# A change to a kernel

A Trainium2 kernel in raw Bass. Each change is traced through the code before it is run; then its result is given, and at the end why.

## The inputs

From the reference program:

~~~python
D_MODEL = 1024
BATCH = 1
SEQ = 512
DEPTH = 1
NSA_HEADS = 8
NSA_KV_GROUPS = 2
NSA_HEAD_DIM = 64
CMP_LEN = 32
CMP_STRIDE = 16
CMP_HIDDEN = 256
SEL_BLOCK = 64
SEL_TOPK = 16
WINDOW = 512
MLA_HEADS = 8
MLA_NOPE = 64
MLA_ROPE = 32
MLA_V = 64
MLA_Q_RANK = 384
MLA_KV_RANK = 256
ROPE_THETA = 10000.0
D_FF = 4 * D_MODEL
Q_BLOCK = 128
EPS = 1e-6
FORCE_BONUS = 1000.0
NSA_HG = NSA_HEADS // NSA_KV_GROUPS
NSA_Q_DIM = NSA_HEADS * NSA_HEAD_DIM
NSA_KV_DIM = NSA_KV_GROUPS * NSA_HEAD_DIM
IN_SPLITS = (NSA_Q_DIM, NSA_KV_DIM, NSA_KV_DIM, NSA_KV_DIM, NSA_KV_DIM, NSA_KV_DIM, NSA_KV_DIM,
             3 * NSA_HEADS, MLA_Q_RANK, MLA_KV_RANK, MLA_ROPE, D_MODEL, D_MODEL)
IN_DIM = sum(IN_SPLITS)
CHUNK = 64
HEAD_SIZE = 64
D_RWKV = D_MODEL
N_RWKV_HEADS = D_RWKV // HEAD_SIZE
D_CONV = D_MODEL
CONV_WIDTH = 31
D_DECAY_LORA = 64
D_AAA_LORA = 64
D_GATE_LORA = 128
D_FF_2 = 4 * D_MODEL
N_BRANCHES = 2
RMS_EPS = 1e-6
LN_EPS = 1e-5
GN_EPS = 64e-5
DECAY_OFFSET = 0.5
def setup_inputs(seed=0):
    out = dict(first_inputs(seed))
    for name, value in second_inputs(seed + 1).items():
        if name != "x":
            out[name + "_2"] = value
    return out
def setup_inputs(seed=0):
    import zlib
    import numpy as np
    out = dict(_drawn_inputs(seed))
    spreads = {}
    factors = {'b_ada': 2.791,
     'g_mix': 4.188,
     'pe_ck': 8.0,
     'pe_cv': 5.324,
     'g_cq': 8.0,
     'g_ckv': 7.805,
     'b_gate_2': 3.369,
     'aaa_a0_2': 3.689,
     'k_k_2': 28.258,
     'ln_x_g_2': 3.965,
     'ln_x_b_2': 8.0,
     'conv_b_2': 4.483,
     'conv_ln_g_2': 3.225,
     'conv_ln_b_2': 8.0,
     'norm_ff_g_2': 3.212}
    for name, (base, spread) in spreads.items():
        noise = np.random.default_rng([zlib.crc32(name.encode()), seed]).standard_normal(out[name].shape)
        drawn = base * np.exp(spread * noise) if base else spread * noise
        out[name] = __import__('jax').numpy.asarray(drawn.astype(out[name].dtype))
    for name, factor in factors.items():
        out[name] = (out[name] * factor).astype(out[name].dtype)
    return out
~~~

## The kernel

This version passes the check below. Parts that the changes do not touch are left out, as marked.

~~~python
from contextlib import ExitStack
import numpy as np
import concourse.bass as bass
from concourse import mybir
F32 = mybir.dt.float32
F32R = mybir.dt.float32r
ACT = mybir.ActivationFunctionType
ALU = mybir.AluOpType
AXIS = mybir.AxisListType.X
P = 128
S = 512
D = 1024
KT = D // P
TT = S // P
# ... lines 15 to 18 left out
CL, CS, CHID = 32, 16, 256
NC = S // CS - CL // CS + 1
# ... lines 21 to 27 left out
RH, RN = 16, 64
CH = 64
NCK = S // CH
LEVELS = 5
# ... lines 32 to 37 left out
NRAW, NHL = 4, 2
# ... lines 39 to 46 left out
    at, n = {}, 0
    for name, w in names:
        at[name] = n
        n += w
    return at, n
VEC, NVEC = vec_columns()
# ... lines 53 to 136 left out
        for lv in range(1, LEVELS + 1):
# ... lines 138 to 165 left out
def raw_slots():
    slot, turn, before = [], [], []
    latest, rest, cks = {}, 0, 0
    for b, (_, what) in enumerate(BLOCKS):
# ... lines 170 to 173 left out
        else:
            n, rest = (rest + 1) % NRAW, rest + 1
# ... lines 176 to 196 left out
PROBS = {tag: TOGETHER[tag] * (lag_t + 1) for tag, (lag_t, _) in LAGS.items()}
TURNED = {tag: TOGETHER[tag] * (lag_o - lag_t + 1) for tag, (lag_t, lag_o) in LAGS.items()}
def attention_steps(tag):
    n, (lag_t, lag_o) = TOGETHER[tag], LAGS[tag]
    steps = len(UNITS[tag]) // n
    both = lambda i: list(range(n * i, n * i + n))
    for i in range(steps + lag_o):
        for kind, at, first in ((("CS", -3, 0), ("CN", -2, 1), ("CT", -1, 2), ("CO", 1, 3)) if tag == "nsa" else ()):
# ... lines 205 to 230 left out
def bank_order():
    out = [("ss", "mix"), ("rb", "mix"), ("mods",)] + AHEAD
    for f in FRONT:
# ... lines 234 to 236 left out
        elif f[0] not in ("bkv", "root"):
            out.append(("rb", f[1]) if f[0] == "norm" else f)
# ... lines 239 to 249 left out
    for f in rwkv_order():
        if f[0] == "part" and f[3] == KT:
            out.append(f[1])
# ... lines 253 to 256 left out
        elif f[0] in IN_BANKS:
            out.append(f)
# ... lines 259 to 267 left out
    bank, turn, used, at = {}, {}, [0] * NBANK, [0] * 6
# ... lines 269 to 285 left out
        bank[name], turn[name] = b, used[b]
# ... lines 287 to 304 left out
SUM_OF = {"mix": 0, "mlp": 0, "final": 0, "mix2": 1, "conv": 0, "ff2": 1, "final2": 0}
# ... lines 306 to 320 left out
def block1_constants():
# ... lines 322 to 327 left out
    t = np.arange(S).reshape(TT, P).T[:, :, None]
# ... lines 329 to 335 left out
    cos, sin = np.cos(ang).T.astype(f), np.sin(ang).T.astype(f)
    rope = np.zeros((P, S), f)
    rope[64:96] = np.concatenate([cos, cos])
    rope[96:128] = np.concatenate([-sin, sin])
    return {"eye_ones": np.concatenate([np.eye(P, dtype=f), np.ones((P, P), f), over], 1), "alibi": alibi,
            "cmpb": cmpb.reshape(P, TT * NC), "causal": causal, "rope": rope}
def rwkv_constants():
    i, t = np.arange(P)[:, None], np.arange(P)[None, :]
# ... lines 344 to 354 stand in the diff
def build_program(nc, io):
    x_in, vec_in, w_in, out = io["x"], io["vec"], io["w"], io["out"]
    ctx = ExitStack()
    with ctx:
        def sb(name, shape, dt=F32, at=ctx):
            return at.enter_context(nc.sbuf_tensor(name, shape, dt))
        def sem(name):
            return ctx.enter_context(nc.semaphore(name))
# ... lines 363 to 365 left out
        eye, ones = eye_ones[:, 0:P], eye_ones[:, P:2 * P]
# ... lines 367 to 378 left out
        psum = ctx.enter_context(nc.psum_tensor("psum", [P, 8, S], F32))
# ... lines 380 to 437 left out
        with ExitStack() as at:
# ... lines 439 to 442 left out
            def both(name, cols):
                return [work(f"{name}{hh}", cols)[:, :].rearrange("p (t n) -> p t n", t=TT) for hh in range(2)]
# ... lines 445 to 452 left out
            ewall = work("ewall", NCK * (CH + 1))[:, :].rearrange("p (c n) -> p c n", c=NCK)
            ew, ewp = ewall[:, :, 1:], ewall[:, :, 0:CH]
# ... lines 455 to 458 left out
            gate = work("gate", 2 * S)[:, :].rearrange("p (i s) -> p i s", i=2)
            wc = work("wc", 2 * NCK)[:, :].rearrange("p (i c) -> p i c", i=2)
            ao = work("ao", 2 * S)[:, :].rearrange("p (k s) -> p k s", k=2)
# ... lines 462 to 468 stand in the diff
            rp = work("rp", S)
            pts = work("pts", NCK * RN)[:, :].rearrange("p (c n) -> p c n", c=NCK)
            qs = work("qs", NCK * RN)[:, :].rearrange("p (c n) -> p c n", c=NCK)
# ... lines 472 to 475 left out
            sg_in = work("sg_in", GATES_IN * S)[:, :].rearrange("p (m s) -> p m s", m=GATES_IN)
            su = work("su", RN)
        usig, og, tf = tmp[:, 0, :], tmp[:, 1, :], tmp[:, 2, :]
# ... lines 479 to 485 stand in the diff
                aof = sb("aof", [P, KT, S], F32, before)
            coh = sb("coh", [P, 2, KT, S], F32R, at)
            aoh = sb("aoh", [P, 2, KT, S], F32R, at)
# ... lines 489 to 517 left out
        lora_scaled, lh_ready = sem("lora_scaled"), sem("lh_ready")
        lw_loaded = [sem(f"lw_loaded{i}") for i in range(2)]
        pool_f = sem("pool_f")
        mu_ready = sem("mu_ready")
# ... lines 522 to 527 stand in the diff
        ao_put, ao_back = [sem(f"ao_put{i}") for i in range(2)], sem("ao_back")
        gnsq_ready, gnroot_done, ao_done = sem("gnsq_ready"), sem("gnroot_done"), sem("ao_done")
        conv_done, cen_ready, convn_ready = sem("conv_done"), sem("cen_ready"), sem("convn_ready")
# ... lines 531 to 533 left out
        def bank(name):
            return psum[:, BANK[name], :]
        def wait_filled(eng, name):
            eng.wait_ge(filled, FILL[name] + 1)
        def wait_emptied(eng, name):
            eng.wait_ge(emptied[BANK[name]], TURN[name] + 1)
        def emptied_by(ins, name):
            ins.then_inc(emptied[BANK[name]], 1)
        def roots(name):
            if name == "both":
# ... lines 544 to 569 left out
        def _(sp):
            first = VEC["g_cq"]
            sp.dma_start(eye_ones[:, :], io["eye_ones"]).then_inc(const_loaded["eye_ones"], 16)
            for i in range(KT // 2):
                sp.dma_start(x[:, 2 * i:2 * i + 2, :].rearrange("p k s -> p (k s)"), x_in[:, 2 * i * S:2 * i * S + 2 * S]).then_inc(x_loaded[i], 16)
                if i == 2:
                    sp.dma_start(vec[:, 0:first], vec_in[:, 0:first]).then_inc(vec_loaded, 16)
            for b, (kind, what) in enumerate(BLOCKS):
# ... lines 578 to 592 left out
                if what == ("mod", KT - 1, 1):
                    sp.dma_start(vec[:, first:], vec_in[:, first:]).then_inc(vec_rest_loaded, 16)
                    for n, t in (("rope", rope), ("causal", causal), ("cmpb", cmpb), ("alibi", alibi)):
                        dst = {"cmpb": "p a b -> p (a b)"}.get(n)
                        sp.dma_start(t.rearrange(dst) if dst else t[:, :], io[n]).then_inc(const_loaded[n], 16)
# ... lines 598 to 602 left out
        def _(pool):
            low = [0]
            def weights_ahead(n):
                while low[0] <= min(n, len(SPLITS) - 1):
                    s = low[0]
                    pool.wait_ge(hi_done, s + 1)
                    for c in (slice(0, D // 2), slice(D // 2, D)):
# ... lines 610 to 652 left out
            psteps = 0
            for f in rwkv_order():
# ... lines 655 to 660 left out
                elif kind == "kk":
# ... lines 662 to 667 left out
                    pool.tensor_tensor(cw[:, :].rearrange("p (c n) -> p c n", c=NCK), kh[:, :].rearrange("p (c n) -> p c n", c=NCK),
                                       ew[:, :, CH - 1:CH].to_broadcast([P, NCK, CH]), ALU.mult).then_inc(pool_f, 1)
                elif kind == "at":
# ... lines 671 to 678 left out
                    pool.tensor_tensor(sw[:, :].rearrange("p (c n) -> p c n", c=NCK), bh[:, :].rearrange("p (c n) -> p c n", c=NCK),
                                       ew[:, :, CH - 1:CH].to_broadcast([P, NCK, CH]), ALU.mult).then_inc(pool_f, 1)
# ... lines 681 to 687 left out
                                       rkv[:, 0, :].rearrange("p (t c n) -> p t c n", t=TT, c=2),
                                       ew.rearrange("p (t c) n -> p t c n", t=TT), ALU.mult).then_inc(pool_f, 1)
                elif kind == "iy0" and f[2] == 1:
# ... lines 691 to 701 stand in the diff
            fills = [0]
            def begin(name):
                assert FILL[name] == fills[0], (name, BANK_ORDER[fills[0]])
# ... lines 705 to 709 left out
            def three(dst, w, wcols, a, k, first, last, a_moving=True):
                wh, wl = hi_weight(w)[:, wcols], lo_weight(w)[:, wcols]
                h_, l_ = a[:, 0, k], a[:, 1, k]
                if a_moving:
                    pe.matmul(dst, wh, h_, start=first, stop=False)
                    pe.matmul(dst, wh, l_, start=False, stop=False)
                    return pe.matmul(dst, wl, h_, start=False, stop=last)
                pe.matmul(dst, h_, wh, start=first, stop=False)
                pe.matmul(dst, l_, wh, start=False, stop=False)
                return pe.matmul(dst, h_, wl, start=False, stop=last)
            def product(name, what, a, kts, col0=0, event=None):
# ... lines 721 to 724 left out
                for i, k in enumerate(kts):
# ... lines 726 to 729 left out
                    mm = three(bank(name), place(s), slice(col0 + i * P, col0 + i * P + P), a, k, i == 0, i == len(kts) - 1)
# ... lines 731 to 737 left out
            def product_pair(names, a, event, lag=2):
# ... lines 739 to 741 left out
                for i in range(KT + lag):
                    if i < KT:
                        pe.wait_ge(hl_ready, EVENT[event + (i,)] + 1)
                    for name, k in zip(names, (i, i - lag)):
                        if 0 <= k < KT:
                            mm = three(bank(name), place(SPLIT_AT[name]), slice(k * P, k * P + P), a, k, k == 0, k == KT - 1)
# ... lines 748 to 767 left out
            def sum_total(name):
# ... lines 769 to 773 left out
                for i, src in enumerate(sources):
                    for t in range(TT):
                        mm = pe.matmul(bank(("ss", name))[:, t:t + 1], src[:, t * P:t * P + P], ones[:, 0:1],
                                       start=(i, t) == (0, 0), stop=i == len(sources) - 1, skip_group_check=True)
                mm.then_inc(filled, 1)
            def spread(name, norm=None, cols=None):
                begin(("rb", name))
                pe.wait_ge(rs_ready, [n for n, _ in NORMS].index(norm or name) + 1)
                for t in range(TT):
                    mm = pe.matmul(bank(("rb", name))[:, t * P:t * P + P], roots(cols or name)[:, t:t + 1].to_broadcast([P, P]), eye, start=True, stop=True)
                mm.then_inc(filled, 1)
            def attention(tag, units, at):
                base = {"nsa": 0, "mla": len(NSA_UNITS)}[tag]
                probs, turned, scores, values = at
                for kind, us in attention_steps(tag):
                    if kind == "CN":
                        continue
                    if kind == "CS":
# ... lines 792 to 795 left out
                        for qt in range(TT):
                            for i in range(2):
                                rows, g = slice(64 * i, 64 * i + 64), 2 * us // HG
# ... lines 799 to 927 left out
            for f in FRONT:
                kind = f[0]
                if kind == "z":
                    product(f, f, ah, range(KT))
# ... lines 932 to 937 left out
                elif kind == "vt":
                    begin(f)
                    wait_emptied(pe, ("z", (7, 9)[f[1]]))
                    for t in range(TT):
                        mm = pe.transpose(bank(f)[:, t * P:t * P + P], vT[:, f[1], t * P:t * P + P], eye)
                    mm.then_inc(filled, 1)
                elif kind == "gt":
                    begin(f)
                    wait_emptied(pe, ("z", 10))
                    for t in range(TT):
                        mm = pe.transpose(bank(f)[:, t * 32:t * 32 + 32], gT[:, t * P:t * P + P], eye[0:32, 0:32])
# ... lines 949 to 963 left out
            def nsa_scores(h, qt, br):
                rows = slice(64 * (h % 2), 64 * (h % 2) + 64)
# ... lines 966 to 976 left out
            for h in range(MH):
                product(("uq", h), ("uq", h // 2), cqh, range(3), (h % 2) * 3 * P, event=("cq",) if h == 0 else None)
            for i in range(MH // 2):
                product(("uk", i), ("uk",), cqh, range(3, 5), i * 2 * P, event=("ckv",) if i == 0 else None)
            s = SPLIT_AT[("uv",)]
            pe.wait_ge(lo_done, 2 * s + 2)
            for t in range(TT):
                begin(("uv", t))
                for k in range(2):
                    mm = three(bank(("uv", t)), place(s), slice(k * S, k * S + S), cqh[:, :, :, t * P:t * P + P], 3 + k,
# ... lines 987 to 1000 left out
            for m in range(16):
                product(("gate", m), ("gate", m), ah, range(KT))
# ... lines 1003 to 1005 left out
            for m in range(KT):
                product(("on", m), ("nm", m), oh, range(4))
                product(("om", m), ("nm", m), oh, range(4, 8), col0=4 * P)
                if m == 0:
                    ada(4)
            for m in range(KT):
                product(("wo", m), ("wo", m), yh, range(KT), event=("y",) if m == 0 else None)
            sum_total("mlp")
            spread("mlp")
            def mlp(n, first, last):
                for half, c in mlp_order():
                    for m in range(KT):
                        if half == 1 and n == 2 and c == 0 and m <= EARLY:
                            if m == EARLY:
                                product(("fc1", n, c, m), ("fc1", n, c, m), ah, range(KT), event=first)
                        elif half == 1 and (c, m) == (0, 0):
                            product_pair([("fc1", n, c, 0), ("fc1", n, c, 1)], ah, first)
                        elif half == 1 and (n, c, m) != (1, 0, 1):
                            product(("fc1", n, c, m), ("fc1", n, c, m), ah, range(KT))
# ... lines 1025 to 1027 left out
                            continue
                        else:
                            product(("fc2", n, c, m), ("fc2", n, c, m), hidden[c % 2], range(KT), event=("hid", n, c) if m == 0 else None)
                for name in last:
# ... lines 1032 to 1037 stand in the diff
                    what, k0, k1 = f[1:]
                    n = SPLIT_AT[what]
                    if k0 == 0:
                        pe.wait_ge(lo_done, 2 * n + 1)
                        free(what)
                    for k in range(k0, k1):
# ... lines 1044 to 1049 left out
                        mm = three(bank(what), place(n), slice(k * P, k * P + P), ah, k, k == 0, k == KT - 1)
# ... lines 1051 to 1058 left out
                elif kind == "spreads":
                    spread("final")
                    spread("mix2", cols="both")
# ... lines 1062 to 1067 left out
                if kind in ("lw2", "la2", "lg2"):
                    pe.wait_ge(lw_loaded[j % 2], 16 * (j // 2 + 1))
                    pe.wait_ge(lh_ready, 3 if kind == "lg2" else 2)
                    rows, cols, i = {"lw2": (slice(0, LORA), slice(0, P), 0), "la2": (slice(LORA, P), slice(0, P), 0),
                                     "lg2": (slice(0, P), slice(P, 2 * P), 1)}[kind]
# ... lines 1073 to 1077 left out
                elif kind in ("kkb", "gnb"):
                    src = nrt if kind == "kkb" else gnt
                    pe.wait_ge(nrm_ready if kind == "kkb" else gnr_ready, j + 1)
                    for t in range(TT):
                        for hh in range(2):
                            mm = pe.matmul(b[RN * hh:RN * hh + RN, t * P:t * P + P],
                                           src[:, 2 * t + hh:2 * t + hh + 1].to_broadcast([P, RN]), eye, start=True, stop=True)
# ... lines 1085 to 1087 left out
                elif kind == "tok":
# ... lines 1089 to 1093 left out
                    for t in range(TT):
                        cols = slice(t * P, t * P + P)
                        src = (arow[:, t, 0, :], sw[:, cols], cw[:, cols], rkv[:, 2, cols])[i]
                        mm = pe.transpose(b[:, cols], src, eye)
                elif kind in ("mb", "mk"):
                    hh = f[2]
                    rows = slice(RN * hh, RN * hh + RN)
                    src = bh if kind == "mb" else kh
                    pe.wait_ge(at_ready, j + 1)
                    pe.wait_ge(pool_f, POOL_F * j + 6)
                    for t, own in own_chunks:
                        mm = pe.matmul(b[own, t * P:t * P + P], src[rows, t * P + own.start:t * P + own.stop],
                                       arow[rows, t, :, own], start=True, stop=True)
                elif kind == "inv":
                    hh, lv = f[2], f[3]
                    if lv == 0:
# ... lines 1110 to 1118 stand in the diff
                    wait_emptied(pe, ("tok", j, 3))
                    for t, own in own_chunks:
                        mm = pe.matmul(b[own, t * RN:t * RN + RN], ka[hh][own, t, :], vtk[own, t, hh * RN:hh * RN + RN], start=True, stop=True)
# ... lines 1122 to 1137 stand in the diff
                                       start=True, stop=True)
                elif kind == "rr":
                    for hh in range(2):
# ... lines 1141 to 1166 left out
                elif kind in ("pt", "qq"):
                    rows = slice(CH * f[2], CH * f[2] + CH)
                    for t in range(TT):
                        dst = [b[RN * hh:RN * hh + RN, t * RN:t * RN + RN] for hh in range(2)]
                        of = [slice(RN * hh, RN * hh + RN) for hh in range(2)]
                        for hh in range(2):
                            if kind == "pt":
                                mm = pe.matmul(dst[hh], tav[rows, t, 0, hh, :], btok[rows, t, of[hh]], start=True, stop=True)
                            else:
                                pe.matmul(dst[hh], btok[rows, t, of[hh]], tav[rows, t, 1, hh, :], start=True, stop=False)
                                mm = pe.matmul(dst[hh], ktok[rows, t, of[hh]], vtk[rows, t, of[hh]], start=False, stop=True)
                elif kind == "st":
# ... lines 1179 to 1185 left out
                    for hh in range(2):
                        rows = slice(RN * hh, RN * hh + RN)
                        mm = pe.matmul(b[rows, 0:RN], pts[rows, c, :], state(c)[rows, :], start=True, stop=True)
                elif kind == "ost":
                    wait_emptied(pe, ("st", j, NCK - 2))
                    wait_emptied(pe, ("rr", j))
                    for c in range(1, NCK):
                        for hh in range(2):
                            rows, cols = slice(RN * hh, RN * hh + RN), slice(c * CH, c * CH + CH)
# ... lines 1195 to 1212 left out
            for m in range(KT):
                product(("pr", m), ("pr", m), aoh, range(KT))
# ... lines 1215 to 1218 left out
            for m in range(KT):
                product(("pc", m), ("pc", m), coh, range(KT), event=("conv",) if m == 0 else None)
            for m in range(KT):
                product(("wo2", m), ("wo2", m), ah, range(KT), event=("y2",) if m == 0 else None)
            for m in range(EARLY):
# ... lines 1224 to 1226 left out
                for k in range(KT):
# ... lines 1228 to 1233 left out
                    mm = three(bank(what), place(SPLIT_AT[what]), slice(k * P, k * P + P), hidden[1], k, k == 0, k == KT - 1)
# ... lines 1235 to 1240 left out
        def _(act):
            split = [0]
            def weights_ahead(n):
                while split[0] <= min(n, len(SPLITS) - 1):
# ... lines 1245 to 1251 left out
                    act.activation(hi_weight(place(s)), raw_of(SPLITS[s]), ACT.Copy).then_inc(hi_done, 1)
                    split[0] += 1
            def squares(name, src, wait):
# ... lines 1255 to 1257 left out
            def square(name, k, src, scale=1.0):
                if name in SUM_OF and k == 0:
                    dst = sq_sum[:, SUM_OF[name], :]
# ... lines 1261 to 1263 left out
                else:
                    n = SQ_SLOT[name, k]
                    dst = sq[:, n % 2, :]
# ... lines 1267 to 1275 left out
                act.activation(dst, src, ACT.Square, scale=scale).then_inc(sq_ready, 1)
# ... lines 1277 to 1279 left out
            def high(event, dst, bias=0.0):
                n = EVENT[event]
                act.wait_ge(pre_split, n + 1)
                act.activation(dst, tmp[:, n % NTMP, :], ACT.Identity, bias=bias).then_inc(hi_ready, 1)
            def empty(name, dst, src=None, **kw):
                wait_filled(act, name)
                emptied_by(act.activation(dst, bank(name) if src is None else src, kw.pop("func", ACT.Copy), **kw), name)
# ... lines 1287 to 1293 left out
            for m in range(KT):
# ... lines 1295 to 1304 left out
                act.activation(tmp[:, n % NTMP, :], spread_x[m], ACT.Identity, bias=mod[:, m:m + 1], scale=modg[:, m:m + 1]).then_inc(pre_split, 1)
# ... lines 1306 to 1308 left out
            for f in AHEAD + FRONT:
# ... lines 1310 to 1337 left out
                elif m in (4, 5):
                    wait_filled(act, f)
                    for g in range(G):
                        rows = slice(64 * g, 64 * g + 64)
                        act.activation(kcd[0:64, m - 4, g, :], z[rows, :], ACT.Copy).then_inc(act_step, 1)
# ... lines 1343 to 1346 left out
                elif m in (6, 8):
                    wait_filled(act, f)
                    dst = ksd if m == 6 else kwd
# ... lines 1350 to 1364 left out
            def attention(tag, units, probs, turned, st):
                base = {"nsa": 0, "mla": len(NSA_UNITS)}[tag]
                per_pair = 2 * TT * (2 if tag == "nsa" else 1)
                for kind, u in attention_order(tag):
                    if kind == "CS":
                        act.wait_ge(cneg_ready, u + 1)
                        for i in range(2):
                            act.activation(cp[:, i, :, :], cp[:, i, :, :], ACT.Exp, scale=SLOPES[2 * u + i]).then_inc(cexp_done, 1)
# ... lines 1373 to 1386 left out
                    elif kind == "S":
# ... lines 1388 to 1390 left out
                        act.activation(probs[:, u % PROBS[tag], 0:w], probs[:, u % PROBS[tag], 0:w], ACT.Exp, bias=st[:, u % PROBS[tag], 0:1],
                                       scale=-1.0, accum_out=st[:, u % PROBS[tag], 1:2]).then_inc(exp_done, 1)
# ... lines 1393 to 1397 left out
                    elif (u + 1) % per_pair == 0:
                        act.wait_ge(o_done, base + u + 1)
                        pair = u // per_pair + (H // 2 if tag == "mla" else 0)
                        act.activation(oh[:, 0, pair, :], psum[:, obank(pair), :], ACT.Copy).then_inc(o_hi, 1)
            attention("nsa", NSA_UNITS, sm, turned_nsa, stat)
            for h in range(MH):
                weights_ahead(SPLIT_AT["uq", h // 2] + 1)
                wait_filled(act, ("uq", h))
                act.activation(qcat[0:NOPE, h, :], bank(("uq", h))[0:NOPE, :], ACT.Copy, scale=-DQK ** -0.5).then_inc(nope_done, 1)
# ... lines 1407 to 1459 left out
            def final_squares(k):
# ... lines 1461 to 1465 left out
                square("mix2", k, x[:, k, :], scale=vcol("g_final", k))
# ... lines 1467 to 1479 left out
            for f in rwkv_order():
                kind, j = f[0], f[1]
                if kind == "part":
# ... lines 1483 to 1487 left out
                    if what[0] == "rkv":
# ... lines 1489 to 1493 left out
                        act.activation(rkvp[:, RKV_SLOT[i], 1:S + 1], bank(what), ACT.Copy, scale=vcol("mu_rkv_2", 8 * i + j)).then_inc(mu_ready, 1)
                    elif what[0] == "glu":
# ... lines 1496 to 1498 left out
                        empty(what, usig, func=ACT.Sigmoid)
                    else:
                        empty(what, merge_gate(what[1]), func=ACT.Sigmoid, bias=vcol("b_gate_2", what[1]))
                elif kind == "gput":
                    act.wait_ge(factor_done, 3)
                    empty(("glu", 0, 1), usig, func=ACT.Sigmoid)
# ... lines 1505 to 1507 left out
                elif kind == "factor":
# ... lines 1509 to 1512 left out
                    act.activation(rkvp[:, RKV_SLOT[j], 1:S + 1], bank(("rkv", 0, j)), ACT.Copy, scale=vcol("mu_rkv_2", 8 * j)).then_inc(mu_ready, 1)
# ... lines 1514 to 1516 left out
                elif kind == "hidden":
                    wait_emptied(act, ("lora", j, 0))
                    pre = (btok, ktok)[j].rearrange("p t n -> p (t n)")
                    if j == 0:
                        act.activation(lh[0:LORA, 0, :], pre[0:LORA, :], ACT.Tanh).then_inc(lh_ready, 1)
                        act.activation(lh[LORA:P, 0, :], pre[LORA:P, :], ACT.Copy).then_inc(lh_ready, 1)
                    else:
                        act.activation(lh[:, 1, :], pre, ACT.Sigmoid).then_inc(lh_ready, 1)
                elif kind == "lw2":
                    if j:
                        wait_filled(act, ("tok", j - 1, 1))
                    empty(f, sw[:, :], func=ACT.Sigmoid, bias=vcol("decay_w0_2", j))
                elif kind == "la2":
                    if j:
                        act.wait_ge(pool_f, POOL_F * (j - 1) + 4)
                    empty(f, rate[:, :], func=ACT.Sigmoid, bias=vcol("aaa_a0_2", j))
                elif kind == "lg2":
                    if j >= 2:
                        act.wait_ge(ao_done, j - 1)
                    empty(f, gate[:, j % 2, :])
                    if j + 2 < KT:
                        act.dma_start(lwt[:, j % 2, :], io["lw"][j + 2]).then_inc(lw_loaded[j % 2], 16)
                elif kind == "kk":
# ... lines 1540 to 1551 left out
                    act.activation(ewi[:, :], cw[:, :], ACT.Exp, scale=DECAY).then_inc(exp_ready, 1)
                    act.activation(ew, cw[:, :].rearrange("p (c n) -> p c n", c=NCK), ACT.Exp, scale=-DECAY).then_inc(exp_ready, 1)
# ... lines 1554 to 1556 left out
                elif kind == "tok":
                    if f[2] == 0:
                        empty(f, ftok[:, :, :, 0, :], bank(f).rearrange("p (t h n) -> p t h n", t=TT, h=2))
# ... lines 1560 to 1566 stand in the diff
                    empty(f, tav[:, :, :, f[2], :], bank(f).rearrange("p (t a n) -> p t a n", t=TT, a=2))
                elif kind == "qq":
                    wait_filled(act, f)
                    if j:
                        wait_emptied(act, ("st", j - 1, NCK - 2))
                    emptied_by(act.activation(qs[:, f[2]::2, :], bank(f)[:, 0:TT * RN].rearrange("p (c n) -> p c n", c=TT), ACT.Copy), f)
                elif kind == "ost":
# ... lines 1574 to 1578 left out
                    act.activation(og, psum[:, OBANK, :], ACT.Copy).then_inc(og_ready, 1)
# ... lines 1580 to 1592 left out
                elif kind == "aosplit":
                    act.wait_ge(ao_back, 16)
                    act.activation(aoh[:, 0, j, :], aof[:, j, :], ACT.Copy).then_inc(ao_hi, 1)
# ... lines 1596 to 1638 left out
        def _(dve):
            steps = [0]
            def step(ins):
                steps[0] += 1
                ins.then_inc(dve_step, 1)
                dve.wait_ge(dve_step, steps[0])
# ... lines 1645 to 1685 left out
            def ada_take(s, k):
# ... lines 1687 to 1693 left out
                else:
                    dve.wait_ge(ada_used, n)
                    ins = dve.scalar_tensor_tensor(ada_sum(s), raw_of(what), vcol("c", k), ada_sum(s), ALU.mult, ALU.add)
# ... lines 1697 to 1701 left out
            def take_mod(m, k):
# ... lines 1703 to 1711 left out
                else:
                    into = mod_sum[m % 2] if k == KT - 1 else total
                    ins = dve.scalar_tensor_tensor(into, w, vcol("c", k), total, ALU.mult, ALU.add)
                ins.then_inc(mod_taken, 1)
            def mod_tile(m):
# ... lines 1717 to 1720 left out
                both = bank(("mods",))[:, 2 * m:2 * m + 2]
                dve.tensor_tensor(mod[:, m:m + 1], both[:, 0:1], vcol("b_ada", m), ALU.add).then_inc(mod_ready, 1)
                ins = dve.scalar_tensor_tensor(modg[:, m:m + 1], both[:, 1:2], mod[:, KT + m:KT + m + 1], vcol("g_mix", m), ALU.add, ALU.mult)
# ... lines 1724 to 1748 left out
            for f in FRONT:
# ... lines 1750 to 1753 left out
                elif kind == "bkv":
                    kv = f[1]
                    wait_emptied(dve, ("z", 4 + kv))
                    for g in range(G):
                        for hi in range(2):
                            src = kcd[:, kv, g, hi * CS:hi * CS + NC * CS].rearrange("p (c r) -> p r c", r=CS)[:, ::2, :]
# ... lines 1760 to 1772 left out
            def attention(tag, units, probs, st, bias, slope, gate):
# ... lines 1774 to 1787 left out
                for kind, u in attention_order(tag):
# ... lines 1789 to 1801 left out
                    if kind == "CN":
# ... lines 1803 to 1808 left out
                        dve.tensor_tensor(cparts, cparts, cs[:, :].unsqueeze(2).to_broadcast([P, 2 * TT, NC]), ALU.mult).then_inc(c_ready, 1)
# ... lines 1810 to 1855 left out
            dve.tensor_copy(kcat[64:96, 1:MH, :], kcat[64:96, 0:1, :].to_broadcast([32, MH - 1, S])).then_inc(krot_done, 1)
# ... lines 1857 to 1870 left out
                    emptied_by(dve.tensor_tensor(sg[:, m, :], bank(("on", m)), sg[:, m, :], ALU.mult), ("on", m))
# ... lines 1872 to 1935 left out
            def roots_of_both():
# ... lines 1937 to 1945 left out
                dve.tensor_tensor(roots("both"), roots("mix2"), roots("final"), ALU.mult).then_inc(rs_ready, 1)
            taps = [0, CONV]
            def convolve(n):
# ... lines 1949 to 1951 left out
                for w in range(done, min(done + n, CONV)):
                    src, tap, acc = upad[:, w:w + S], vcol("conv_w_2", 8 * w + j), x[:, j, :]
                    if w == 0:
                        ins = dve.tensor_scalar(acc, src, tap, vcol("conv_b_2", j), ALU.mult, ALU.add)
                    else:
                        ins = dve.scalar_tensor_tensor(acc, src, tap, acc, ALU.mult, ALU.add)
# ... lines 1958 to 1964 left out
            for f in rwkv_order():
# ... lines 1966 to 2014 left out
                elif kind == "xn":
# ... lines 2016 to 2019 left out
                    if j == KT - 1:
                        spread_used("final")
                        dve.wait_ge(xn_ready, 1)
                        step(dve.tensor_copy(rp[:, :], x[:, 0, :]))
                elif kind == "scale":
# ... lines 2025 to 2028 left out
                    for q in ((0, 1), (2,))[i]:
                        cols = slice(0, P) if i else slice(q * LORA, q * LORA + LORA)
                        mu = vcol("mu_lora_2", 8 * q, 8) if last else omu[:, 24 + 8 * q:32 + 8 * q]
                        ins = dve.tensor_tensor(w[:, :, cols], w[:, :, cols],
                                                mu.unsqueeze(2).to_broadcast([P, KT, cols.stop - cols.start]), ALU.mult)
# ... lines 2034 to 2037 left out
                elif kind == "hidden":
# ... lines 2039 to 2042 left out
                    step(dve.tensor_tensor(pre, bank(("lora", j, 0)), root_both, ALU.mult))
# ... lines 2044 to 2052 left out
                elif kind == "kk":
# ... lines 2054 to 2062 left out
                    step(dve.tensor_scalar(tf, rate[:, :], -1.0, vcol("k_a_2", j), ALU.add, ALU.mult))
# ... lines 2064 to 2075 left out
                elif kind == "kkb":
# ... lines 2077 to 2080 left out
                    step(dve.tensor_copy(wc[:, j % 2, :], ew[:, :, CH - 1]))
# ... lines 2082 to 2102 left out
                elif kind == "conv":
                    convolve(f[2])
                elif kind == "iy0" and f[2] == 0:
# ... lines 2106 to 2113 stand in the diff
                        dve.wait_ge(opa_done if kind == "mb" else opv_done, j)
                    own, both_chunks = ((ma, mr) if kind == "mb" else (ka, kr))
                    full = bank(f).rearrange("p (t n) -> p t n", t=TT)
                    steps[0] += 1
                    dve.tensor_tensor(own[f[2]], full[:, :, 0:CH], strict.unsqueeze(1).to_broadcast([P, TT, CH]), ALU.mult).then_inc(dve_step, 1)
                    emptied_by(dve.tensor_tensor(both_chunks[f[2]].rearrange("p t (c n) -> p t c n", c=2),
                                                 full[:, :, CH:P].unsqueeze(2).to_broadcast([P, TT, 2, CH]),
# ... lines 2121 to 2135 stand in the diff
                    if j:
                        dve.wait_ge(ost_done, j)
                    emptied_by(dve.tensor_tensor(rp[:, :].rearrange("p (t n) -> p t n", t=TT), bank(f).rearrange("p (t n) -> p t n", t=TT),
# ... lines 2139 to 2164 left out
                elif kind == "gnend":
# ... lines 2166 to 2168 left out
                    step(dve.scalar_tensor_tensor(og, og, vcol("ln_x_b_2", j), bv[:, j % 2, :], ALU.add, ALU.add))
# ... lines 2170 to 2178 left out
            for k in range(KT):
                if k == KT - 1:
                    dve.wait_ge(conv_done, KT)
                ins = dve.scalar_tensor_tensor(x[:, k, :], bank(("convmean",)), -1.0 / D, x[:, k, :], ALU.mult, ALU.add)
# ... lines 2183 to 2237 left out
def columns_of(v):
    return v.reshape(-1, P).T
def padded(a, n=D):
    return a if a.shape[1] == n else np.concatenate([a, np.zeros((P, n - a.shape[1]), a.dtype)], 1)
def block_of(what, w):
# ... lines 2243 to 2259 left out
    if kind == "ck":
        src = w["w_ck1"] if what[1] == 0 else w["w_cv1"]
# ... lines 2262 to 2287 left out
    if kind in ("pr", "pc", "wo2"):
        src = w[{"pr": "w_rwkv_proj_2", "pc": "w_conv_proj_2", "wo2": "w_out_2"}[kind]]
# ... lines 2290 to 2295 left out
def kernel(**inputs):
# ... lines 2297 to 2317 left out
    both = np.concatenate([w["decay_w2_2"], w["aaa_a2_2"]], 0)
# ... lines 2319 to 2328 left out
~~~

## The check

Each version is built for the chip and then run in the instruction-level simulator with its race detector on. The run must end, and the outputs must be finite and agree with the reference within bounds. A version can fail by a data race, a semaphore race, a deadlock, NaN or inf, wrong values, a read of memory that it has not written, or a refusal by the build. The simulator fills memory that was never written with NaN and refuses most reads of bytes that still belong to an earlier tile. The race detector takes semaphore waits and drains, with what follows from them, as order. Queue order serves between TensorE's matmuls and transposes, except in the row-tile case below; on another engine it does not order a compute instruction's write after an earlier compute instruction's read, whatever the distance. It also counts as data races, when nothing orders them, two engines on one PSUM bank and 32-partition quadrant, reads included; two matmuls from different row tiles of one tiling mode into one bank and quadrant; and two Pool instructions in which different Q7 cores both read or both write the same 16 partitions, the cores being counted from each operand's start partition. A wait on an engine's compute instruction covers its earlier compute instructions. Most reads of SBUF or PSUM bytes last written under another tensor's name are refused, padding included.

## Change 1, to the kernel above

~~~diff
--- before.py
+++ after.py
@@ -344,11 +344,13 @@
     same = i // CH == t // CH
     own = lambda m: np.where(i < CH, m[:, :CH], m[:, CH:])
     out = [own(i < t), same & (i <= t), np.broadcast_to(np.arange(S) % CH > 0, (P, S))]
+    folded = lambda m: np.tile(m[:, :CH // 2] | m[:, CH // 2:], 2)
     for lv in range(LEVELS + 1):
         b = 1 << lv
         joins = (i // (2 * b) == t // (2 * b)) & (i // b % 2 == 0) & (t // b % 2 == 1)
-        out.append(own(joins if lv == 0 else joins.T))
-    out.append(own(i == t))
+        out.append(own(joins) if lv == 0 else folded(own(joins.T)))
+    even = np.broadcast_to(i // (CH // 2) % 2 == 0, (P, CH // 2))
+    out.append(np.concatenate([folded(own(i == t))[:, :CH // 2], even], 1))
     out.append(i // RN == t // RN)
     return np.concatenate(out, 1).astype(np.float32)
 CONSTS = {"rw": (1 + LEVELS + 1 + 1) * CH + 2 * P + S, "eye_ones": 2 * P + H // 2, "alibi": S, "cmpb": TT * NC, "causal": S, "rope": S}
@@ -462,7 +464,8 @@
             assert taken[0] <= 4 * KT * S
             ma, mr = both("ma", TT * CH), both("mr", TT * P)
             ka, kr = both("ka", TT * CH), both("kr", TT * P)
-            ix, iy, ip = both("ix", TT * CH), both("iy", TT * CH), both("ip", TT * CH)
+            ix, iyd, ip = both("ix", TT * CH // 2), both("iyd", TT * CH // 2), both("ip", TT * CH // 2)
+            iy, joint = both("iy", TT * CH), both("joint", TT * CH)
             ftok = work("ftok", 2 * S)[:, :].rearrange("p (t h a n) -> p t h a n", t=TT, h=2, a=2)
             tav = work("tav", 2 * S)[:, :].rearrange("p (t a h n) -> p t a h n", t=TT, a=2, h=2)
             btok, ktok, vtk = (work(n, S)[:, :].rearrange("p (t n) -> p t n", t=TT) for n in ("btok", "ktok", "vtk"))
@@ -479,7 +482,8 @@
         strict, incl, later = rw[:, 0:CH], rw[:, CH:CH + P], rw[:, CH + P:CH + P + S]
         rest = rw[:, CH + P + S:]
         level = [rest[:, CH * lv:CH * (lv + 1)] for lv in range(LEVELS + 1)]
-        own_eye = rest[:, CH * (1 + LEVELS):CH * (2 + LEVELS)]
+        own_eye = rest[:, CH * (1 + LEVELS):CH * (1 + LEVELS) + CH // 2]
+        even_rows = rest[:, CH * (1 + LEVELS) + CH // 2:CH * (1 + LEVELS) + CH // 2 + 1]
         heads = rest[:, CH * (2 + LEVELS):CH * (2 + LEVELS) + P]
         with ExitStack() as at:
             with ExitStack() as before:
@@ -522,6 +526,7 @@
         cw_ready, exp_ready = sem("cw_ready"), sem("exp_ready")
         kk0_ready, kksq_ready, nrm_ready = sem("kk0_ready"), sem("kksq_ready"), sem("nrm_ready")
         kmod_ready, rk_ready, at_ready = sem("kmod_ready"), sem("rk_ready"), sem("at_ready")
+        left_done = [sem(f"left_done{hh}") for hh in range(2)]
         iy0_done, pool_step = [sem(f"iy0_done{hh}") for hh in range(2)], sem("pool_step")
         opv_done, opa_done, ost_done, og_ready = sem("opv_done"), sem("opa_done"), sem("ost_done"), sem("og_ready")
         u_ready, kkroot_done, gnr_ready = sem("u_ready"), sem("kkroot_done"), sem("gnr_ready")
@@ -691,11 +696,13 @@
                     wait_emptied(pool, ("mb", j, 1))
                     if j:
                         wait_filled(pool, ("tav", j - 1, 1))
-                    pool.tensor_tensor(ip[1], ma[1], level[0].unsqueeze(1).to_broadcast([P, TT, CH]),
+                    pool.tensor_tensor(iy[1], ma[1], level[0].unsqueeze(1).to_broadcast([P, TT, CH]),
                                        ALU.mult).then_inc(pool_step, 1)
-                    psteps += 1
+                    pool.wait_ge(pool_step, psteps + 1)
+                    pool.tensor_tensor(iyd[1], iy[1][:, :, 0:CH // 2], iy[1][:, :, CH // 2:CH], ALU.add).then_inc(pool_step, 1)
+                    psteps += 2
                     pool.wait_ge(pool_step, psteps)
-                    pool.tensor_tensor(iy[1], ip[1], own_eye.unsqueeze(1).to_broadcast([P, TT, CH]), ALU.add).then_inc(iy0_done[1], 1)
+                    pool.tensor_tensor(iyd[1], iyd[1], own_eye.unsqueeze(1).to_broadcast([P, TT, CH // 2]), ALU.add).then_inc(iy0_done[1], 1)
             weights_ahead(len(SPLITS))
         @block.tensor
         def _(pe):
@@ -1032,6 +1039,9 @@
                     sum_total(name)
             mlp(1, ("mlp",), ())
             own_chunks = [(t, slice(CH * c, CH * c + CH)) for t in range(TT) for c in range(2)]
+            quarter = lambda q: slice(CH // 2 * q, CH // 2 * q + CH // 2)
+            own_quarters = [(t, quarter(q), quarter(q % 2), quarter(t)) for t in range(TT) for q in range(4)]
+            own_halves = [(t, quarter(2 * c), quarter(2 * c + 1), quarter(t)) for t in range(TT) for c in range(2)]
             for f in rwkv_order():
                 kind, j = f[0], f[1]
                 if kind == "part":
@@ -1110,9 +1120,8 @@
                         pe.wait_ge(iy0_done[hh], j + 1)
                     else:
                         wait_emptied(pe, ("iy", j, hh, lv))
-                    for t, own in own_chunks:
-                        dst, src = b[own, t * CH:t * CH + CH], iy[hh][own, t, :]
-                        mm = pe.matmul(dst, src, eye[own, own], start=True, stop=True)
+                    for t, own, at, folded in own_quarters:
+                        mm = pe.matmul(b[own, folded], iyd[hh][own, t, :], eye[own, own], start=True, stop=True)
                 elif kind == "akv":
                     hh = f[2]
                     wait_emptied(pe, ("mk", j, hh))
@@ -1122,16 +1131,25 @@
                 elif kind == "ip":
                     hh, lv = f[2], f[3]
                     wait_emptied(pe, ("inv", j, hh, lv - 1))
-                    for t, own in own_chunks:
-                        mm = pe.matmul(b[own, t * CH:t * CH + CH], ma[hh][own, t, :], ix[hh][own, t, :], start=True, stop=True)
+                    if lv < LEVELS:
+                        for t, own, at, folded in own_quarters:
+                            mm = pe.matmul(b[own, folded], ma[hh][own, t, at], ix[hh][own, t, :], start=True, stop=True)
+                    else:
+                        for t, even, odd, folded in own_halves:
+                            mm = pe.matmul(b[odd, folded], ma[hh][even, t, CH // 2:CH], ix[hh][even, t, :], start=True, stop=True)
                 elif kind == "iy":
                     hh, lv = f[2], f[3]
                     wait_emptied(pe, ("ip", j, hh, lv))
-                    for t, own in own_chunks:
-                        mm = pe.matmul(b[own, t * CH:t * CH + CH], ip[hh][own, t, :], iy[hh][own, t, :], start=True, stop=True)
+                    if lv < LEVELS:
+                        for t, own, at, folded in own_quarters:
+                            mm = pe.matmul(b[own, folded], ip[hh][own, t, :], iyd[hh][own, t, :], start=True, stop=True)
+                    else:
+                        for t, own in own_chunks:
+                            mm = pe.matmul(b[own, t * CH:t * CH + CH // 2], joint[hh][own, t, :], iyd[hh][own, t, :], start=True, stop=True)
                 elif kind == "tav":
                     hh = f[2]
                     wait_emptied(pe, ("iy", j, hh, LEVELS))
+                    pe.wait_ge(left_done[hh], j + 1)
                     wait_emptied(pe, ("akv", j, hh))
                     for t, own in own_chunks:
                         mm = pe.matmul(b[own, t * P:t * P + P], iy[hh][own, t, :], ftok[own, t, hh, :, :].rearrange("p a n -> p (a n)"),
@@ -1560,7 +1578,10 @@
                     else:
                         empty(f, (btok, ktok, vtk)[f[2] - 1][:, :, :], bank(f).rearrange("p (t n) -> p t n", t=TT))
                 elif kind == "inv":
-                    empty(f, ix[f[2]], bank(f)[:, 0:TT * CH].rearrange("p (t n) -> p t n", t=TT))
+                    empty(f, ix[f[2]], bank(f)[:, 0:TT * CH // 2].rearrange("p (t n) -> p t n", t=TT))
+                    if f[3] == LEVELS - 1:
+                        wait_emptied(act, ("iy", j, f[2], LEVELS - 1))
+                        act.activation(iy[f[2]][:, :, 0:CH // 2], iyd[f[2]], ACT.Copy, scale=even_rows).then_inc(left_done[f[2]], 1)
                 elif kind == "akv":
                     empty(f, ftok[:, :, f[2], 1, :], bank(f)[:, 0:TT * RN].rearrange("p (t n) -> p t n", t=TT))
                 elif kind == "tav":
@@ -2106,8 +2127,12 @@
                     wait_emptied(dve, ("mb", j, 0))
                     if j:
                         wait_filled(dve, ("tav", j - 1, 0))
-                    step(dve.tensor_tensor(ip[0], ma[0], level[0].unsqueeze(1).to_broadcast([P, TT, CH]), ALU.mult))
-                    dve.tensor_tensor(iy[0], ip[0], own_eye.unsqueeze(1).to_broadcast([P, TT, CH]), ALU.add).then_inc(iy0_done[0], 1)
+                    for hh in range(2 if j == 0 else 0):
+                        step(dve.tensor_tensor(joint[hh][:, :, CH // 2:CH], level[LEVELS][:, 0:CH // 2].unsqueeze(1).to_broadcast([P, TT, CH // 2]),
+                                               own_eye.unsqueeze(1).to_broadcast([P, TT, CH // 2]), ALU.mult))
+                    step(dve.tensor_tensor(iy[0], ma[0], level[0].unsqueeze(1).to_broadcast([P, TT, CH]), ALU.mult))
+                    step(dve.tensor_tensor(iyd[0], iy[0][:, :, 0:CH // 2], iy[0][:, :, CH // 2:CH], ALU.add))
+                    dve.tensor_tensor(iyd[0], iyd[0], own_eye.unsqueeze(1).to_broadcast([P, TT, CH // 2]), ALU.add).then_inc(iy0_done[0], 1)
                 elif kind in ("mb", "mk"):
                     wait_filled(dve, f)
                     if j:
@@ -2121,15 +2146,20 @@
                                                  incl.rearrange("p (c n) -> p c n", c=2).unsqueeze(1).to_broadcast([P, TT, 2, CH]), ALU.mult), f)
                 elif kind == "ip":
                     wait_filled(dve, f)
-                    emptied_by(dve.tensor_tensor(ip[f[2]], bank(f)[:, 0:TT * CH].rearrange("p (t n) -> p t n", t=TT),
-                                                 level[f[3]].unsqueeze(1).to_broadcast([P, TT, CH]), ALU.mult), f)
+                    product = bank(f)[:, 0:TT * CH // 2].rearrange("p (t n) -> p t n", t=TT)
+                    dst = ip[f[2]] if f[3] < LEVELS else joint[f[2]][:, :, 0:CH // 2]
+                    emptied_by(dve.tensor_tensor(dst, product, level[f[3]][:, 0:CH // 2].unsqueeze(1).to_broadcast([P, TT, CH // 2]), ALU.mult), f)
                 elif kind == "iy":
                     wait_filled(dve, f)
                     if f[3] == 1:
                         dve.wait_ge(iy0_done[f[2]], j + 1)
                     else:
                         wait_emptied(dve, ("iy", j, f[2], f[3] - 1))
-                    emptied_by(dve.tensor_tensor(iy[f[2]], bank(f)[:, 0:TT * CH].rearrange("p (t n) -> p t n", t=TT), iy[f[2]], ALU.add), f)
+                    if f[3] < LEVELS:
+                        emptied_by(dve.tensor_tensor(iyd[f[2]], bank(f)[:, 0:TT * CH // 2].rearrange("p (t n) -> p t n", t=TT), iyd[f[2]], ALU.add), f)
+                    else:
+                        joined = bank(f)[:, 0:TT * CH].rearrange("p (t n) -> p t n", t=TT)
+                        emptied_by(dve.tensor_copy(iy[f[2]][:, :, CH // 2:CH], joined[:, :, 0:CH // 2]), f)
                 elif kind == "rr":
                     wait_filled(dve, f)
                     dve.wait_ge(pool_f, POOL_F * j + 6)
~~~

### Trace

1. Hunks in order.
- Constants: levels 1 to 5 become `folded`; the `own_eye` block becomes 32 columns of identity plus 32 of `even`.
- Buffers: `ix`, `iyd`, `ip` have TT*32 columns; `iy`, `joint` have TT*64.
- Views: `own_eye` has 32 columns and `even_rows` is [P,1].
- Semaphores: `left_done[2]` is added.
- Pool: head 1's start goes through `iy[1]` into `iyd[1]`.
- PE: `inv`, `ip`, `iy` use 32-row quarters, with a special level 5; `tav` gains a wait.
- ACT: `inv` evacuates 128 columns, and after level 4 writes the left half of `iy`.
- DVE: head 0's start, constant half of `joint`, new `ip` and `iy` evacuations.

2. Constants. `own(m)` is boolean [128,64], so `m[:, :32] | m[:, 32:]` is legal and `np.tile(...,2)` restores 64 columns. For lv 1 to 4, 2b is at most 32, so a joined pair stays in one 32-block and folding loses nothing. For lv 5, b=32, `joins.T` is one for odd-half rows and even-half columns; folded, odd quarters are all ones and even quarters all zeros. The `own_eye` block is 32+32=64 columns. The total is 64+128+512+6*64+64+128=1280, and `CONSTS` gives 8*64+256+512=1280. `even_rows` is column 384+32 of `rest`, inside the `even` part.

3. Space. Per head the old three took 768 floats; the new five take 128*3+256*2=896. Two heads add 256 floats, 1 KiB per partition. The allocator `work` is left out, so no total can be formed. The growth is small.

4. Start value. Level 0 pairs rows 0,1, then 2,3, up to 62,63, always inside a 32-block. `iy[1] = ma[1]*level[0]` is therefore nonzero only in the diagonal 32-block, and adding its halves folds it correctly; `own_eye` then supplies the unit diagonal. Pool waits: the first op increments, `wait_ge(pool_step, psteps + 1)` covers it, the second increments, and `psteps += 2` then `wait_ge(pool_step, psteps)` covers that before the in-place add. For one j from psteps=0 the waits are 1 and 2. All operands start at partition 0 in SBUF, so each Q7 core serves its own partitions. DVE does the same with `step`, which waits each time.

5. Can the start of block j overwrite something still read from j-1? `iy[hh]` was last read by PE's `tav`, and both engines hold `wait_filled(..., ("tav", j - 1, hh))`. `iyd[hh]` was last read by PE in `iy` level 5 and by ACT in the new copy. `tav` waits for `("iy", j, hh, LEVELS)` emptied, which follows that PE read, and for `left_done[hh] >= j+1`, which follows the ACT read. At j=1 the `tav` of 0 needed `left_done` = 1. The chain closes both.

6. PE quarters. q=0..3, t=0..3: `own` = 32q..32q+32, `at` = 0..32 or 32..64, `folded` = 32t..32t+32. `inv` gives iyd^T in the same quarter. `ip` gives `ma[own,t,at]^T @ ix`, the diagonal 32-block, and the folded mask follows. `iy` gives `ip^T @ iyd`, to be added. For q=3, t=3 the bank slice is [96:128, 96:128]. Row tile 32q writes only quadrant q, so no two row tiles meet in one bank and quadrant. Is a start at partition 96 legal? The Trainium skill's TensorE page lists tile positions at 0/32/64/96 and measures 16 tiles of K=M=32, so the hardware rule admits it.

7. Level 5 `ip`. For c=0, `b[32:64, folded]` gets `ma[0:32,t,32:64]^T @ ix[0:32]`, that is (X11 M12)^T; c=1 uses rows 64..96 into 96..128. The two row tiles have different quadrants. DVE then reads all 128 partitions of columns 0:128, although the even quadrants were not written in this turn. Does that read fail? All banks belong to the one tensor `psum`, so the name does not change. The bytes keep earlier finite matmul results if that bank was used before; `BANK` is left out, but by then many full-width [128,512] products (`z`, `gate`, `fc1`, `fc2`) have gone through the rotating banks. The mask is zero there, so `joint` gets zeros in even quarters. The read is ordered behind earlier writers by `filled`.

8. Level 5 `iy`. `joint` odd rows hold [(X11 M12)^T | I], even rows hold zero. Thus `joint^T @ iyd` over 64 rows gives X11 M12 X22 on the even rows and X22 on the odd rows, the right half of the inverse. It lands at t*64..t*64+32, and `joined[:, :, 0:32]` reads exactly these columns. The left half is `iyd * even_rows`: X11 above, zero below. The algebra matches the old level 5.

9. Who writes `joint` first? Columns 32:64 are written for both heads by DVE at j=0 in the `iy0` branch; columns 0:32 by DVE at `ip` level 5. PE's `wait_emptied(pe, ("ip", j, hh, lv))` covers both, being later DVE work. At j=1 DVE rewrites columns 0:32 only after `ip` (1,hh,5) is filled, which PE finishes after its level-5 read at j=0.

10. Loop hazards inside one j. `ix` is rewritten after `inv` fills, later on PE than the `ip` that read it; `ip` likewise against the preceding `iy`. `iyd` is updated in place after the PE `iy` fill, which covers the earlier `inv` read too, and `iy0_done` orders level 1 behind Pool. At level 5 DVE does not write `iyd`, so ACT's read has no competing writer.

11. ACT copy. At lv 4 it waits for `("iy", j, hh, 4)` emptied, already required before PE could fill `inv` 4, so no cycle arises. It writes `iy` columns 0:32 while DVE writes 32:64: disjoint bytes. The old temporary in `iy[1]` came from Pool; DVE waited on `iy0_done[1]` at level 1, and the level-4 emptied count carries that to ACT. `scale=even_rows` is a [P,1] pointer with Copy, the form already used by `scale=vcol(...)`. `left_done[hh]` goes up by one per j, and PE waits j+1; over eight values of j the last is 8.

12. Names: `at` becomes a local of the PE function; the printed use `attention(tag, units, at)` is a parameter, so no printed line reads the outer one there. `product` in the DVE function is a fresh local with no printed call there.

13. Weighing. No printed line leaves an unordered pair, a wrong count or a wrong block. The riskiest new access is DVE's read of even quadrants of the level-5 `ip` bank; the zero rows of `level[LEVELS]` neutralise the stale values and `wait_filled(dve, f)` orders it. Remaining doubt lies in the unseen `work` layout and in the builder's view of partition 96. The forecast is a pass.

Verdict before the run: it passes the check (chance of passing: 80 in 100).

### Result

The version passed the check.

## Why change 1 passed

A near version failed with a data race:

~~~text
PsumBankConflict: PSUM bank conflict (core 0): PE WRITE(psum) and the earlier PE WRITE(psum) both use PSUM bank 2, partitions 0-31, and nothing orders them: the earlier instruction is PE instruction #4496 and engine PE is only synchronized with PE instructions through #4469. PSUM collision: two Tensor Engine matmuls from different row tiles (stationary operands at SBUF partitions 0 and 32, tiling mode 32x32) write the same PSUM bank quadrant (partitions 0-31 and 0-31) without ordering. The PE array runs different row tiles of one tiling mode concurrently; on trn2 this is NRT error 1004 (PSUM_COLLISION) at 4 or more fp32 columns per matmul and silently wrong sums at 1-2 columns.
[cut]
~~~

From that version to this one (the hunks that bear on the fault; 7 others are left out):

~~~diff
--- before.py
+++ after.py
@@ -465,5 +466,5 @@
             ka, kr = both("ka", TT * CH), both("kr", TT * P)
             ix, iyd, ip = both("ix", TT * CH // 2), both("iyd", TT * CH // 2), both("ip", TT * CH // 2)
-            iy, first = both("iy", TT * CH), both("first", TT * CH)
+            iy, joint = both("iy", TT * CH), both("joint", TT * CH)
             ftok = work("ftok", 2 * S)[:, :].rearrange("p (t h a n) -> p t h a n", t=TT, h=2, a=2)
             tav = work("tav", 2 * S)[:, :].rearrange("p (t a h n) -> p t a h n", t=TT, a=2, h=2)
@@ -1038,6 +1041,6 @@
             own_chunks = [(t, slice(CH * c, CH * c + CH)) for t in range(TT) for c in range(2)]
             quarter = lambda q: slice(CH // 2 * q, CH // 2 * q + CH // 2)
-            own_quarters = [(t, quarter(q), quarter(q % 2), quarter(2 * t + q % 2), quarter(t)) for t in range(TT) for q in range(4)]
-            own_halves = [(t, quarter(2 * c), quarter(2 * c + 1), quarter(t), quarter(2 * t + 1)) for t in range(TT) for c in range(2)]
+            own_quarters = [(t, quarter(q), quarter(q % 2), quarter(t)) for t in range(TT) for q in range(4)]
+            own_halves = [(t, quarter(2 * c), quarter(2 * c + 1), quarter(t)) for t in range(TT) for c in range(2)]
             for f in rwkv_order():
                 kind, j = f[0], f[1]
@@ -1139,16 +1142,13 @@
                     wait_emptied(pe, ("ip", j, hh, lv))
                     if lv < LEVELS:
-                        for t, own, at, diagonal, folded in own_quarters:
+                        for t, own, at, folded in own_quarters:
                             mm = pe.matmul(b[own, folded], ip[hh][own, t, :], iyd[hh][own, t, :], start=True, stop=True)
                     else:
-                        for t, own, at, diagonal, folded in own_quarters:
-                            mm = pe.matmul(b[own, diagonal], eye[own, own], iyd[hh][own, t, :], start=True, stop=True)
-                        for t, even, odd, folded, right in own_halves:
-                            mm = pe.matmul(b[odd, t * CH:t * CH + CH // 2], eye[odd, even], iyd[hh][odd, t, :], start=True, stop=True)
-                        for t, even, odd, folded, right in own_halves:
-                            mm = pe.matmul(b[even, right], ip[hh][odd, t, :], iyd[hh][odd, t, :], start=True, stop=True)
+                        for t, own in own_chunks:
+                            mm = pe.matmul(b[own, t * CH:t * CH + CH // 2], joint[hh][own, t, :], iyd[hh][own, t, :], start=True, stop=True)
                 elif kind == "tav":
                     hh = f[2]
                     wait_emptied(pe, ("iy", j, hh, LEVELS))
+                    pe.wait_ge(left_done[hh], j + 1)
                     wait_emptied(pe, ("akv", j, hh))
                     for t, own in own_chunks:
@@ -2125,6 +2128,9 @@
                     if j:
                         wait_filled(dve, ("tav", j - 1, 0))
-                    step(dve.tensor_tensor(first[0], ma[0], level[0].unsqueeze(1).to_broadcast([P, TT, CH]), ALU.mult))
-                    step(dve.tensor_tensor(iyd[0], first[0][:, :, 0:CH // 2], first[0][:, :, CH // 2:CH], ALU.add))
+                    for hh in range(2 if j == 0 else 0):
+                        step(dve.tensor_tensor(joint[hh][:, :, CH // 2:CH], level[LEVELS][:, 0:CH // 2].unsqueeze(1).to_broadcast([P, TT, CH // 2]),
+                                               own_eye.unsqueeze(1).to_broadcast([P, TT, CH // 2]), ALU.mult))
+                    step(dve.tensor_tensor(iy[0], ma[0], level[0].unsqueeze(1).to_broadcast([P, TT, CH]), ALU.mult))
+                    step(dve.tensor_tensor(iyd[0], iy[0][:, :, 0:CH // 2], iy[0][:, :, CH // 2:CH], ALU.add))
                     dve.tensor_tensor(iyd[0], iyd[0], own_eye.unsqueeze(1).to_broadcast([P, TT, CH // 2]), ALU.add).then_inc(iy0_done[0], 1)
                 elif kind in ("mb", "mk"):
@@ -2142,9 +2148,6 @@
                     wait_filled(dve, f)
                     product = bank(f)[:, 0:TT * CH // 2].rearrange("p (t n) -> p t n", t=TT)
-                    if f[3] < LEVELS:
-                        emptied_by(dve.tensor_tensor(ip[f[2]], product, level[f[3]][:, 0:CH // 2].unsqueeze(1).to_broadcast([P, TT, CH // 2]),
-                                                     ALU.mult), f)
-                    else:
-                        emptied_by(dve.tensor_copy(ip[f[2]], product), f)
+                    dst = ip[f[2]] if f[3] < LEVELS else joint[f[2]][:, :, 0:CH // 2]
+                    emptied_by(dve.tensor_tensor(dst, product, level[f[3]][:, 0:CH // 2].unsqueeze(1).to_broadcast([P, TT, CH // 2]), ALU.mult), f)
                 elif kind == "iy":
                     wait_filled(dve, f)
@@ -2156,5 +2159,6 @@
                         emptied_by(dve.tensor_tensor(iyd[f[2]], bank(f)[:, 0:TT * CH // 2].rearrange("p (t n) -> p t n", t=TT), iyd[f[2]], ALU.add), f)
                     else:
-                        emptied_by(dve.tensor_copy(iy[f[2]], bank(f)[:, 0:TT * CH].rearrange("p (t n) -> p t n", t=TT)), f)
+                        joined = bank(f)[:, 0:TT * CH].rearrange("p (t n) -> p t n", t=TT)
+                        emptied_by(dve.tensor_copy(iy[f[2]][:, :, CH // 2:CH], joined[:, :, 0:CH // 2]), f)
                 elif kind == "rr":
                     wait_filled(dve, f)
~~~

It holds because, in every new PE block, each PSUM quadrant is written by a single row tile. The level-5 `iy` block was the place most likely to break. It now issues only `pe.matmul(b[own, t * CH:t * CH + CH // 2], joint[hh][own, t, :], iyd[hh][own, t, :], ...)`. Rows 0-63 write partitions 0-63 and rows 64-127 write 64-127. Stacking `(X11 M12)^T` and the identity in `joint` gives both right-half blocks in one contraction.

The near version built that result from 32-row pieces. `b[own, diagonal]` with `eye[own, own]` wrote quadrant 0 from row tile 0. Then `b[even, right]` with `ip[hh][odd, t, :]` wrote the same quadrant from row tile 32. The message gives stationary operands at SBUF partitions 0 and 32, both writing partitions 0-31 of bank 2. It does not name the lines, but of the lines in the diff only `b[even, right]` writes partitions 0-31 from a stationary operand at partition 32. Disjoint columns did not help.

The deciding rule is in the message and in the Trainium skill's PSUM page: TensorE queue order does not separate different row tiles of one tiling mode writing one bank and quadrant.

The level-5 `ip` block crosses quadrants too, but `b[odd, folded]` receives only the even row tile.

On a chip. No chip run of this version is shown, and a pass in the simulator leaves that open.

The trace in hindsight. Steps 6 and 7 applied the deciding rule: "Row tile 32q writes only quadrant q", and at level 5 "The two row tiles have different quadrants". Step 8 recomputed the algebra of the level-5 `iy` block correctly but did not test its row tiles, although the near version failed there. Step 13 named the stale read as the riskiest access instead.

Step 7 rested on the left-out `BANK` map for earlier writes to the unwritten quadrants, and step 3 on the left-out `work` allocator. The pass settles both doubts for this build and run, and the builder's acceptance of matmul tiles at partition 96.

To carry over. When a matmul is cut into 32-row pieces, list for each PSUM bank and 32-partition quadrant the stationary start partitions that write it within one fill; two different row tiles of one tiling mode there, when nothing orders them, collide even at disjoint columns.
